# A change to a kernel

A Trainium2 kernel in Tile. Each change is traced through the code before it is run; then its result is given, and at the end why.

## The inputs

From the reference program:

~~~python
D_MODEL = 1024
BATCH = 1
SEQ = 512
DEPTH = 2
CHUNK = 64
N_MIXERS = 2
HEAD_SIZE = 64
N_HEADS = D_MODEL // HEAD_SIZE
D_FF = 4 * D_MODEL
CONV_WIDTH = 3
D_DECAY_LORA = 64
D_AAA_LORA = 64
D_MV_LORA = 32
D_GATE_LORA = 160
N_CONV_LAYERS = (DEPTH + 1) // 2
N_RWKV_LAYERS = DEPTH // 2
N_VRES = max(N_RWKV_LAYERS - 1, 0)
N_MOD = 6
NORM_EPS = 1e-6
GN_EPS = 64e-5
N_A_LAYERS = DEPTH // 2
N_B_LAYERS = DEPTH - N_A_LAYERS
GDN_HEADS = 8
GDN_DK = 128
GDN_DV = 128
GDN_KDIM = GDN_HEADS * GDN_DK
GDN_VDIM = GDN_HEADS * GDN_DV
QKV_DIM = 2 * GDN_KDIM + GDN_VDIM
GDN_PROJ_DIM = QKV_DIM + GDN_VDIM + 2 * GDN_HEADS
CONV_WIDTH_2 = 4
SB_HEADS = 8
SB_DH = D_MODEL // SB_HEADS
SB_DIM = SB_HEADS * SB_DH
Q_BLOCK = 128
D_FF_2 = -(-8 * D_MODEL // (3 * 256)) * 256
EPS = 1e-6
_drawn_inputs = setup_inputs
def setup_inputs(seed=0):
    out = dict(first_inputs(seed))
    for name, value in second_inputs(seed + 1).items():
        if name != "x":
            out[name + "_2"] = value
    return out
def setup_inputs(seed=0):
    import zlib
    import numpy as np
    out = dict(_drawn_inputs(seed))
    spreads = {}
    factors = {'rw_w1': 8.0,
     'rw_w2': 8.0,
     'rw_a0': 7.363,
     'rw_a1': 7.137,
     'rw_a2': 7.176,
     'rw_k_k': 2.97,
     'rw_ln_w': 7.011,
     'rw_ln_b': 8.0,
     'attn_norm_2': 5.245,
     'ffn_norm_2': 5.213,
     'gdn_o_gain_2': 8.0,
     'kv_norm_2': 24.507,
     'k_gain_2': 24.186,
     'sb_q_gain_2': 23.656}
    for name, (base, spread) in spreads.items():
        noise = np.random.default_rng([zlib.crc32(name.encode()), seed]).standard_normal(out[name].shape)
        drawn = base * np.exp(spread * noise) if base else spread * noise
        out[name] = __import__('jax').numpy.asarray(drawn.astype(out[name].dtype))
    for name, factor in factors.items():
        out[name] = (out[name] * factor).astype(out[name].dtype)
    return out
~~~

## The kernel

This version passes the check below. Parts that the changes do not touch are left out, as marked.

~~~python
from contextlib import ExitStack
import numpy as np
import concourse.bass as bass
import concourse.tile as tile
from concourse import mybir
from concourse._compat import with_exitstack
F32 = mybir.dt.float32
F32R = mybir.dt.float32r
AF = mybir.ActivationFunctionType
ALU = mybir.AluOpType
P = 128
S = 512
D = 1024
KD = 8
# ... lines 15 to 33 left out
VEC = {n: i * KD for i, n in enumerate(_vec_names())}
NVEC = len(VEC) * KD
VEC_OG = NVEC
VEC_KG = NVEC + 1
VEC_QG = NVEC + 2
NVEC += 3
CST = {}
_c = 0
# ... lines 42 to 48 stand in the diff
NCST = _c
def _consts():
    c = np.zeros((P, NCST), np.float32)
    i = np.arange(P)
    def put(n, a):
        o, w = CST[n]
        c[:, o:o + w] = a
    blk = (i[:, None] // 64) == (i[None, :] // 64)
    put("ident", np.eye(P))
    put("bd1", blk)
    put("hsel", blk[:, ::64])
    put("bdc", np.eye(P) - blk / 64.0)
    put("bdm", blk / 64.0)
    put("strict_bd", blk & (i[:, None] < i[None, :]))
    put("incl_st", (i[:, None] % 64) <= i[None, :64])
    put("addm", np.where(i[None, :] >= i[:, None], 0.0, NEG))
# ... lines 65 to 74 stand in the diff
    kt = k // P
    return np.ascontiguousarray(w.reshape(kt, P, m // bc, bc).transpose(2, 1, 0, 3)).reshape(m // bc, P, kt * bc)
def _cols(*ws, width=P):
    n = ws[0].shape[1] // width
    return np.concatenate([w[:, j * width:(j + 1) * width] for j in range(n) for w in ws], axis=1)
def _feat(v):
    return np.asarray(v).reshape(KD, P).T
def layout(I):
    I = {k: np.asarray(v) for k, v in I.items()}
    A = {}
    A["x"] = np.ascontiguousarray(I["x"][0].T.reshape(KD, P, S).transpose(1, 0, 2))
    vec = np.zeros((P, NVEC), np.float32)
    def put(n, v):
        vec[:, VEC[n]:VEC[n] + KD] = _feat(v)
# ... lines 89 to 126 left out
        sl = slice(m * P, (m + 1) * P)
# ... lines 128 to 154 left out
NRAW = 4
NSPL = 2
PSB = {"mm": 2, "pA": 2, "pB": 2, "pC": 1, "pO": 1}
class Ctx:
    pass
class Kern:
    def __init__(self, ctx, tc, A, out):
        self.ctx, self.tc, self.nc, self.A, self.out = ctx, tc, tc.nc, A, out
        self.const = ctx.enter_context(tc.tile_pool(name="const", bufs=1))
        self.wp = ctx.enter_context(tc.tile_pool(name="wp", bufs=3))
        self.pp = ctx.enter_context(tc.tile_pool(name="pp", bufs=1, space=bass.MemoryType.PSUM))
# ... lines 166 to 179 left out
    def C(self, n):
        if n in self.fill:
            return self.fill[n][:, :]
        o, w = CST[n]
        return self.cst[:, o:o + w]
    def V(self, n, k=None):
        o = VEC[n]
        return self.vec[:, o:o + KD] if k is None else self.vec[:, o + k:o + k + 1]
    def phase(self, name):
        st = ExitStack()
        self.tmp = st.enter_context(self.tc.tile_pool(name="t" + name, bufs=2))
        return st
    def t(self, pool, tag, shape=(P, S), dt=F32, bufs=None):
        if tag in ("c0", "c1", "c2"):
            bufs = 1
        return pool.tile(list(shape), dt, tag=tag, name=tag, bufs=bufs)
    def ps(self, tag):
        return self.pp.tile([P, S], F32, tag=tag, name=tag, bufs=PSB[tag])
    def psa(self, tag="pA"):
        return self.ps("pA")
    def psm(self):
        return self.ps("mm")
    def wstream(self, src, kt=KD):
        nc = self.nc
        for ap in src:
            raw = self.t(self.wp, "raw", (P, KD, P), F32, NRAW)
            rv = raw[:, :kt, :]
            nc.sync.dma_start(rv, ap.rearrange("p (k c) -> p k c", k=kt))
            yield self.wsplit(rv, kt)
    def wsplit(self, rv, kt=KD, n=P):
        hi = self.t(self.wp, "whi", (P, KD, P), F32R, NSPL)[:, :kt, :n]
        lo = self.t(self.wp, "wlo", (P, KD, P), F32R, NSPL)[:, :kt, :n]
        self.split(rv, hi, lo)
        return hi, lo
    def mm(self, w, ahi, alo, ps=None, kt=KD, start=True, stop=True, msz=P):
        nc = self.nc
        hi, lo = w
# ... lines 217 to 227 left out
        ps = [self.psm(), self.psm()]
# ... lines 229 to 234 left out
    def tiles(self, ws, n, ahi, alo):
        for p in self.mm2(ws, ahi, alo):
            yield p
        for _ in range(n - 2):
            yield self.mm(next(ws), ahi, alo)
    def pmul(self, out, a, b, op=ALU.mult):
        self.nc.gpsimd.tensor_tensor(out, a, b, op)
# ... lines 242 to 245 left out
        hi = [self.t(pool, f"{tag}h{k}", (P, S), F32R, bufs) for k in range(n)]
        lo = [self.t(pool, f"{tag}l{k}", (P, S), F32R, bufs) for k in range(n)]
# ... lines 248 to 252 left out
        self.last_act = nc.scalar.activation(e, c, AF.Silu)
# ... lines 254 to 258 left out
        for kk in range(2):
# ... lines 260 to 268 left out
        ps = self.psa("adaps")
# ... lines 270 to 274 left out
        for _ in range(n):
# ... lines 276 to 286 left out
    def rstd(self, ps, eps, out=None, scale=-0.5, tag="t1"):
        nc = self.nc
        l = self.t(self.tmp, tag)
        nc.scalar.activation(l, ps, AF.Ln, bias=self.C(eps))
        r = out if out is not None else self.t(self.tmp, "t2" if tag == "t1" else "c2")
        nc.scalar.activation(r, l, AF.Exp, scale=scale)
        return r
# ... lines 294 to 296 left out
        nc.scalar.activation(t, r, AF.Square, scale=float(np.sqrt(0.5)))
        nc.vector.scalar_tensor_tensor(t, ps, eps, t, ALU.add, ALU.mult)
        nc.vector.scalar_tensor_tensor(r, t, 1.5, r, ALU.subtract, ALU.mult, reverse0=True)
        return r
    def norm_rstd(self, out=None):
        ps = self.psa("normps")
# ... lines 303 to 307 left out
        sh, sc = self.mod[i][3 * j], self.mod[i][3 * j + 1]
        G = self.t(self.tmp, "G", (P, KD))
        nc.vector.scalar_tensor_tensor(G, sc, 1.0, self.V(f"norm_g{i}{j}"), ALU.add, ALU.mult)
        hi, lo = (None, None) if keep is not None else self.acts(pool, tag)
# ... lines 312 to 321 left out
        hi, lo = self.acts(pool, tag)
# ... lines 323 to 326 left out
    def add_x(self, ps, m, gate=None, last=None):
# ... lines 328 to 335 left out
        nc, A = self.nc, self.A
# ... lines 337 to 370 left out
        ws = self.tiles(self.wstream([self.A[name][b] for b in range(8)]), 8, yh, yl)
# ... lines 372 to 374 left out
    def out_proj2(self, name, pool, tag, Y, gate=None):
        src = self.A[name]
# ... lines 377 to 383 left out
        raw = self.t(self.wp, "raw", (P, KD, P), F32, NRAW)
        self.nc.sync.dma_start(raw, src[:, :, n * P:].rearrange("b p c -> p b c"))
        hi, lo = self.wsplit(raw)
# ... lines 387 to 391 left out
        nc, A = self.nc, self.A
# ... lines 393 to 419 left out
            down(3, prev)
    def table(self, after=None, name="natural_log_exp_and_others"):
        if after is None:
            self.nc.scalar.preload_act_table_set(name)
# ... lines 424 to 499 stand in the diff
                self.rwkv_proj(pool, scr, mr, nrm)
            yk = outer.enter_context(tc.tile_pool(name="ry", bufs=1))
            Y = [self.t(yk, f"y{k}") for k in range(KD)]
            with self.phase("rb"), tc.tile_pool(name="rb", bufs=1) as pool:
                self.table(self.last_act)
                omk = self.t(pool, "omk", (P, KD))
                nc.vector.tensor_scalar(omk, self.V("k_a"), -1.0, 1.0, ALU.mult, ALU.add)
                one65 = self.t(pool, "one65", (P, 8, 65))
# ... lines 508 to 522 stand in the diff
    def rwkv_proj(self, pool, scr, mr, nrm):
        nc, A = self.nc, self.A
        tt, stt, ts = nc.vector.tensor_tensor, nc.vector.scalar_tensor_tensor, nc.vector.tensor_scalar
        act = nc.scalar.activation
        def T(tag, shape=(P, S), bufs=1):
            return self.t(pool, tag, shape, F32, bufs)
        rr = self.norm_rstd()
        sh, scl = self.mod[1][0], self.mod[1][1]
        G = self.t(self.tmp, "G", (P, KD))
# ... lines 532 to 549 left out
        def lora(j, c0, ns, ps, start=True, stop=True):
# ... lines 551 to 570 left out
        def kout(m, ps):
# ... lines 572 to 574 left out
            sq = self.t(self.tmp, "t0")
            act(sq, t, AF.Square, scale=self.V("k_k", m))
            pk = self.psa()
            for c in range(4):
                nc.tensor.matmul(pk[:, 2 * c:2 * c + 2], sq[:, c * P:(c + 1) * P], self.C("hsel"), start=True, stop=True)
            ts(nrm[:, m, :], pk[:, 0:8], 1e-24, None, ALU.max)
        def w2(m, c0):
            raw = self.t(self.wp, "raw", (P, KD, P), F32, NRAW).rearrange("p k c -> p (k c)")[:, :256]
            nc.sync.dma_start(raw, A["l2"][m][:, c0:c0 + 256])
# ... lines 584 to 589 stand in the diff
                ps = self.psa("lo2")
# ... lines 591 to 597 stand in the diff
            ps = self.psa("lo2")
            for q, (a, b) in enumerate(((wh, Tg[0]), (wh, Tg[1]), (wl, Tg[0]))):
                nc.tensor.matmul(ps, a[:, 0:P], b, start=q == 0, stop=False)
            nc.vector.tensor_copy(wh[64:96, P:], wl[64:96, P:].bitcast(F32))
            nc.tensor.matmul(ps, wh[0:96, P:], Tg2[0:96, :], start=False, stop=True)
            t = self.t(self.tmp, "t2")
# ... lines 604 to 606 left out
        ws = self.tiles(self.wstream(wk), 8, *mr)
        for m in range(2):
            kout(m, next(ws))
        pw = self.ps("pB")
        lora(1, 0, (P,), (pw,), stop=False)
        kout(2, next(ws))
        lora(4, P, (P,), (pw,), start=False)
        kout(3, next(ws))
        Tw, Ta = small(AF.Tanh, pw[0:64, :]), small(AF.Copy, pw[64:P, :])
        pg, pg2 = self.ps("pB"), self.ps("pC")
# ... lines 617 to 625 left out
        nc.scalar.copy(Tg2[0:32, :], t[0:32, :])
        nc.scalar.copy(Tg2[64:96, :], t[0:32, :])
        tt(Tg2[32:64, :], t[0:32, :], Tg2[0:32, :].bitcast(F32), ALU.subtract)
        mix(3, mv)
        for m in range(5, 8):
            lora2(2 * m - 10)
            lora2(2 * m - 9)
# ... lines 633 to 639 stand in the diff
        for m in range(KD):
            t = self.t(self.tmp, "t2")
# ... lines 642 to 791 stand in the diff
                                                                   space=bass.MemoryType.DRAM) as dp:
            rb = self.t(pool, "rfin")
            self.norm_rstd(rb)
            fa = self.t(pool, "fa", (P, KD))
            nc.vector.tensor_tensor(fa, self.V("final_g"), self.V("attn_norm0"), ALU.mult)
            ah, al = self.gained(pool, lambda k: fa[:, k:k + 1], "a")
# ... lines 798 to 800 left out
            r12 = self.t(pool, "r12")
# ... lines 802 to 813 left out
                nc.tensor.matmul(pt[:, c * 16:(c + 1) * 16], ab[:, c * P:(c + 1) * P], self.C("ident")[:16, :16],
                                 start=True, stop=True)
# ... lines 816 to 827 left out
            pt = self.psa("gt")
# ... lines 829 to 831 left out
            ngc = self.t(pool, "ngc", (P, 4, 8))
            gc = pt[:, 0:32].rearrange("p (c h) -> p c h", c=4)
            nc.scalar.activation(ngc, gc, AF.Copy, scale=-1.0)
            kdc = self.t(pool, "kdc", (P, 4, 8))
            nc.vector.tensor_tensor(kdc, pt[:, 32:64].rearrange("p (c h) -> p c h", c=4), ngc, ALU.add)
            nc.scalar.activation(kdc, kdc, AF.Exp)
            pr = self.psa("gr")
            for c in range(4):
                nc.tensor.matmul(pr[0:8, c * P:(c + 1) * P], g[:, c, :], self.C("tri_incl"), start=True, stop=True)
            gcr = self.t(pool, "gcr", (8, S))
            nc.scalar.copy(gcr, pr[0:8, :])
            ber = self.t(pool, "ber", (8, S))
            self.sigmoid(ber, ab[0:8, :])
            rows = dp.tile([2, 8, S], F32, name="rows")
            nc.sync.dma_start(rows[0], gcr)
# ... lines 847 to 859 stand in the diff
        e = self.t(pool, tag, shape)
        nc.scalar.activation(e, z, AF.Abs)
        nc.scalar.activation(e, e, AF.Exp, scale=-1.0)
        nc.scalar.activation(e, e, AF.Ln, bias=self.C("one"))
        nc.vector.scalar_tensor_tensor(out, z, 0.0, e, ALU.max, ALU.add)
        return e
    def sigmoid(self, e, c, eng=None):
        nc = self.nc
        n = e.shape[0]
        (eng or nc.gpsimd).tensor_scalar(e, c, -40.0, None, ALU.max)
        nc.scalar.activation(e, e, AF.Exp, scale=-1.0)
        nc.scalar.activation(e, e, AF.Ln, bias=self.C("one")[:n])
        nc.scalar.activation(e, e, AF.Exp, scale=-1.0)
    def silu(self, pool, c):
# ... lines 874 to 880 stand in the diff
            return self.t(pool, tag, shape, F32, bufs)
        def v3(a):
            return a.rearrange("p (c t) -> p c t", c=4)
        gcb, beb = T("gcb"), T("beb")
        nc.sync.dma_start(gcb, rows[0, hd:hd + 1, :].to_broadcast([P, S]))
        nc.sync.dma_start(beb, rows[1, hd:hd + 1, :].to_broadcast([P, S]))
# ... lines 887 to 890 left out
        for c in range(4):
            nc.scalar.activation(Dm[:, c * P:(c + 1) * P], gcb[:, c * P:(c + 1) * P], AF.Exp,
                                 bias=ngc[:, c, hd:hd + 1])
        s = {}
        for t in "qkv":
# ... lines 896 to 904 left out
            if t != "v":
# ... lines 906 to 909 left out
                rr = self.rstd(pn, "eps6")
                stt(c, c, 128.0 ** -0.5 if t == "q" else 1.0, rr, ALU.mult, ALU.mult)
        ps = self.mm(next(ws), ah, al)
# ... lines 913 to 918 left out
        LT, At = T("LT"), T("At", bufs=2)
        pk, pq = self.psa("pk"), self.psa("pq")
        for c in range(4):
            sl = slice(c * P, (c + 1) * P)
            nc.tensor.matmul(pk[:, sl], k[:, sl], kb[:, sl], start=True, stop=True)
            nc.tensor.matmul(pq[:, sl], k[:, sl], q[:, sl], start=True, stop=True)
        tt(At, pq, Dm, ALU.mult)
        tt(v3(Dm), v3(Dm), self.C("strict")[:, None, :].to_broadcast([P, 4, P]), ALU.mult)
        stt(LT, pk, -1.0, Dm, ALU.mult, ALU.mult)
        pk, pv = self.psa("pkt"), self.psa("pvt")
# ... lines 929 to 936 stand in the diff
            nc.scalar.activation(bv[:, sl], pv[:, sl], AF.Copy, scale=beta[:, c, hd:hd + 1])
# ... lines 938 to 944 stand in the diff
            sl = slice(c * P, (c + 1) * P)
            pp = self.ps("pC")
            pr, pu, pS = pp[:, 0:P], pp[:, P:2 * P], pp[:, 2 * P:3 * P]
            if c > 0:
                nc.tensor.matmul(pr, ke[:, sl], Sst, start=True, stop=True)
                rhs = T("rhs", (P, P), 2)
                tt(rhs, bv[:, sl], pr, ALU.subtract)
# ... lines 952 to 954 left out
            U = T("U", (P, P), 2)
            nc.scalar.copy(U, pu)
            if c < 3:
                nc.tensor.matmul(pS, kd[:, sl], U, start=True, stop=True)
                Sn = T("S", (P, P), 2)
# ... lines 960 to 970 left out
        sq = self.t(self.tmp, "c1")
        nc.scalar.activation(sq, o, AF.Square)
        pn = self.ps("pC")
        nc.tensor.matmul(pn, self.C("ones128"), sq, start=True, stop=True)
        rr = self.rstd(pn, "eps6", tag="c1")
        tt(o, o, rr, ALU.mult)
        stt(o, o, self.vec[:, VEC_OG:VEC_OG + 1], z, ALU.mult, ALU.mult)
    def ffn(self, i, last=False):
        nc, A = self.nc, self.A
# ... lines 980 to 1019 left out
        nc, A, tc = self.nc, self.A, self.tc
# ... lines 1021 to 1035 left out
    def sb_head(self, pool, h, ws, ka, qa, rb, qg, O):
        nc = self.nc
        tt, stt = nc.vector.tensor_tensor, nc.vector.scalar_tensor_tensor
        def T(tag, shape=(P, S), bufs=1):
            return self.t(pool, tag, shape, F32, bufs)
        def normed(ps, tag, gain):
            a = T(tag, bufs=2)
            tt(a, ps, rb, ALU.mult)
            sq = self.t(self.tmp, "t0")
            nc.scalar.activation(sq, a, AF.Square)
            pn = self.psa("pn")
            nc.tensor.matmul(pn, self.C("ones128"), sq, start=True, stop=True)
            rr = self.refine(self.rstd(pn, "eps6"), pn, 1e-6)
            stt(a, a, gain, rr, ALU.mult, ALU.mult)
            return a
        R = self.t
        k = normed(self.mm(next(ws), *ka), "sk", self.vec[:, VEC_KG:VEC_KG + 1])
        ps = self.mm(next(ws), *ka)
        v = T("sv")
        tt(v, ps, rb, ALU.mult)
        q = normed(self.mm(next(ws), *qa), "sq", qg)
# ... lines 1057 to 1063 stand in the diff
        acc = None
        att = [None] * 4
        ones, suf = self.sbc
        for i in range(3, -1, -1):
            n = S - i * P
            sl = slice(i * P, S)
            pz = self.ps("pB")
# ... lines 1071 to 1078 left out
            pc = self.ps("pC")
# ... lines 1080 to 1108 left out
        order = [(i, j, b) for i in range(2) for j in jord for b in range(4)]
# ... lines 1110 to 1162 left out
~~~

## The check

Each version is built for the chip and then run in the instruction-level simulator with its race detector on. The run must end, and the outputs must be finite and agree with the reference within bounds. A version can fail by a data race, a semaphore race, a deadlock, NaN or inf, wrong values, a read of memory that it has not written, or a refusal by the build. The simulator fills memory that was never written with NaN and refuses most reads of bytes that still belong to an earlier tile. Tile gives a tile its slot at its first write; tiles of one tag take their slots in the order in which the code first writes them, while other ready work may be reordered; a deadlock over slots is found when the kernel is built.

## Change 1, to the kernel above

~~~diff
--- before.py
+++ after.py
@@ -42,7 +42,7 @@
 for _n, _w in (
     ("ident", 128), ("bd1", 128), ("hsel", 2), ("bdc", 128), ("bdm", 128),
     ("strict_bd", 128), ("incl_st", 64), ("addm", 128), ("strict", 128), ("tri_incl", 128), ("suffix", 128),
-    ("lv16", 128), ("lv32", 128), ("lv64", 128),
+    ("lv2", 128), ("lv4", 128), ("lv8", 128), ("lv16", 128), ("lv32", 128), ("id64", 64), ("lc1", 64),
     ):
     CST[_n] = (_c, _w)
     _c += _w
@@ -65,10 +65,14 @@
     put("strict", i[:, None] < i[None, :])
     put("tri_incl", i[:, None] <= i[None, :])
     put("suffix", i[:, None] > i[None, :])
-    for b in (16, 32, 64):
+    for b in (1, 2, 4, 8, 16, 32):
         same = (i[:, None] // (2 * b)) == (i[None, :] // (2 * b))
         m = same & ((i[:, None] // b) % 2 == 1) & ((i[None, :] // b) % 2 == 0)
-        put(f"lv{b}", m)
+        if b > 1:
+            put(f"lv{b}", m)
+        else:
+            put("lc1", m.T[:, :64] + m.T[:, 64:])
+    put("id64", np.eye(P)[:, :64] + np.eye(P)[:, 64:])
     return c
 def _blocks(w, bc=P):
     k, m = w.shape
@@ -424,76 +428,60 @@
         else:
             with self.tc.issue_after(after.ins):
                 self.nc.scalar.preload_act_table_set(name)
-    def inv_scratch(self, dp, n, bufs=2):
-        nc = self.nc
-        sc = []
-        z = self.t(self.wp, "raw", (P, KD, P), F32, NRAW).rearrange("p k c -> p (k c)")[:, :129]
-        nc.gpsimd.memset(z, 0.0)
-        for i in range(bufs):
-            d1 = dp.tile([n * 129 * P], F32, name=f"ivd{i}")
-            d2 = dp.tile([n * 129 * P], F32, name=f"ive{i}")
-            nc.sync.dma_start(d2[:].rearrange("(n p c) -> p n c", n=n, p=P), z[:, None, :].to_broadcast([P, n, 129]))
-            sc.append((d1, d2))
-        return sc
-    def tri_inv(self, pool, sc, LT, n, top):
+    def inv_steps(self, pool, L1, LT, LB, n, XF, top, bufs=2):
         nc = self.nc
         tt = nc.vector.tensor_tensor
-        d1, d2 = sc
-        def diag(d):
-            return d[:].rearrange("(u z) -> u z", z=2064)[:, 0:2048].rearrange("u (r k) -> u r k", k=P)[:, :, 0:16]
-        def full(d):
-            return d[:].rearrange("(c z) -> c z", z=129 * P)[:, 0:P * P].rearrange("c (p k) -> p c k", k=P)
-        nm = 8 * n
-        nc.sync.dma_start(full(d1), LT)
-        M = self.t(pool, "ivM", (nm, 16, 16))
-        nc.sync.dma_start(M, diag(d1))
-        X16 = self.t(pool, "ivX16", (nm, 16, 16))
-        T16 = self.t(pool, "ivT16", (nm, 16, 16))
-        nc.gpsimd.memset(X16, 0.0)
-        nc.gpsimd.memset(X16.rearrange("p i j -> p (i j)")[:, 0:256:17], 1.0)
-        for j in range(15):
-            k = 15 - j
-            self.pmul(T16[:, :k, :j + 1], M[:, j, j + 1:][:, :, None].to_broadcast([nm, k, j + 1]),
-                      X16[:, j, :j + 1][:, None, :].to_broadcast([nm, k, j + 1]))
-            self.pmul(X16[:, j + 1:, :j + 1], X16[:, j + 1:, :j + 1], T16[:, :k, :j + 1], ALU.add)
-        nc.sync.dma_start(diag(d2), X16)
-        X = self.t(pool, "ivX", (P, n, P), bufs=2 if top == 32 else 1)
-        nc.sync.dma_start(X, full(d2))
-        XT = self.t(pool, "ivXT", (P, n, P), bufs=2)
-        def flip():
-            nc.vector.transpose(XT.rearrange("p n c -> p (n c)"), X.rearrange("p n c -> p (n c)"))
-        flip()
-        b = 16
-        while b <= top:
-            msk = self.C(f"lv{b}")[:, None, :].to_broadcast([P, 4, P])
-            for h in range(0, n, 4):
-                def prod(lhsT, rhs, o):
-                    ps = self.ps("pB").rearrange("p (n c) -> p n c", n=4)
-                    for q in range(4):
-                        nc.tensor.matmul(ps[:, q], lhsT[:, h * (lhsT is not T) + q], rhs[:, o + q], start=True, stop=True)
-                    return ps
-                T = None
-                pt = prod(LT, X, h)
-                T = self.t(pool, "ivT", (P, 4, P))
-                tt(T, pt, msk, ALU.mult)
-                if b > 16:
-                    p2 = prod(T, XT, h)
-                if b < top:
-                    p1 = prod(XT, T, 0)
-                    tt(X[:, h:h + 4], p1, X[:, h:h + 4], ALU.add)
-                if b > 16:
-                    tt(XT[:, h:h + 4], p2, XT[:, h:h + 4], ALU.add)
-            if b == 16:
-                flip()
+        X = self.t(pool, "ivX", (P, n, 64), bufs=bufs)
+        XT = self.t(pool, "ivXT", (P, n, 64), bufs=bufs)
+        def flip(o, i):
+            nc.vector.transpose(o.rearrange("p n c -> p (n c)"), i.rearrange("p n c -> p (n c)"))
+        def halves(ps):
+            v = ps.rearrange("p (e n c) -> p e n c", e=2, n=n)
+            return v[:, 0], v[:, 1]
+        self.pmul(XT, L1, self.C("id64")[:, None, :].to_broadcast([P, n, 64]), ALU.add)
+        flip(X, XT)
+        yield
+        yield
+        b = 2
+        while b <= 32:
+            pt, p2 = halves(self.ps("pB"))
+            msk = self.C(f"lv{b}").rearrange("p (h c) -> p h c", h=2)[:, None, :, :].to_broadcast([P, n, 2, 64])
+            T = self.t(pool, "ivT", (P, n, 2, 64))
+            for q in range(n):
+                nc.tensor.matmul(pt[:, q], LB[:, q], X[:, q], start=True, stop=True)
+            yield
+            tt(T, pt[:, :, None, :].to_broadcast([P, n, 2, 64]), msk, ALU.mult)
+            yield
+            for q in range(n):
+                nc.tensor.matmul(p2[:, q], T[:, q].rearrange("p h c -> p (h c)"), XT[:, q], start=True, stop=True)
+            yield
+            if b == 32 and top == 64:
+                p1, pe = halves(self.ps("pB"))
+                for q in range(n):
+                    nc.tensor.matmul(p1[0:64, q], XT[0:64, q], T[0:64, q, 0, :], start=True, stop=True)
+                tt(X[0:64], X[0:64], p1[0:64], ALU.add)
+            if b < 32:
+                tt(XT, XT, p2, ALU.add)
+                flip(X, XT)
+            else:
+                for h in range(2):
+                    pr = slice(64 * h, 64 * h + 64)
+                    tt(XF[pr, :, pr], XT[pr], p2[pr], ALU.add)
+            yield
             b *= 2
-        return XT
+        if top == 64:
+            for q in range(n):
+                nc.tensor.matmul(p1[64:P, q], LT[0:64, q, 64:P], X[0:64, q], start=True, stop=True)
+            nc.scalar.copy(X[64:P], p1[64:P])
+            for q in range(n):
+                nc.tensor.matmul(pe[0:64, q], X[64:P, q], XF[64:P, q, 64:P], start=True, stop=True)
+            nc.scalar.copy(XF[0:64, :, 64:P], pe[0:64])
     def rwkv(self):
         nc, A, tc = self.nc, self.A, self.tc
         with ExitStack() as outer:
             dp = outer.enter_context(tc.tile_pool(name="rd", bufs=1, space=bass.MemoryType.DRAM))
             scr = {n: [dp.tile([P, S], F32, name=f"s{n}{m}") for m in range(KD)] for n in "kvwag"}
             keep = outer.enter_context(tc.tile_pool(name="rk", bufs=1))
-            sc = self.inv_scratch(dp, 4)
             nrm = self.t(keep, "nrm", (P, KD, 8))
             mr = self.acts(keep, "mr")
             with self.phase("ra"), tc.tile_pool(name="ra", bufs=1) as pool:
@@ -508,15 +496,13 @@
                 nc.gpsimd.memset(one65, 1.0)
                 nc.gpsimd.memset(one65[:, :, 0:1], 0.0)
                 bds, q = {}, 0
-                for n in ("A", "B", "K", "V", "NB", "NK"):
-                    bds[n] = [self.t(pool, f"bd{n}{i}", (P, 4, 2, 64)) for i in range(1 if n in "BK" else 2)]
+                for n in ("A", "B", "K", "V", "NB", "NK", "X", "S", "U"):
+                    bds[n] = [self.t(pool, f"bd{n}{i}", (P, 1 if n in "SU" else 4, 2, 64))
+                              for i in range(1 if n in "BK" else 2)]
                     for z in bds[n]:
                         (nc.vector if q % 2 else nc.gpsimd).memset(z, 0.0)
                         q += 1
-                ws = self.tiles(self.wstream([A["rkv"][b] for b in range(8)]), 8, *mr)
-                self.nunit = 0
-                for m in range(KD):
-                    self.wkv_pair(pool, m, next(ws), scr, sc, bds, nrm, omk, one65, Y)
+                self.wkv(pool, self.wstream([A["rkv"][b] for b in range(8)]), mr, scr, bds, nrm, omk, one65, Y)
                 self.sqtag = "c0"
                 self.out_proj2("rwo", keep, "mr", Y, self.mod[1][2])
                 self.sqtag = "t0"
@@ -584,6 +570,7 @@
             hl = [self.t(pool, f"l2{x}", (P, 256), F32R, 2) for x in "hl"]
             self.split(raw, *hl)
             return hl
+        sig = []
         def lora2(m):
             wh, wl = w2(m, 0)
             for nm, T2, c0 in (("w", Tw, 0), ("a", Ta, P)):
@@ -591,7 +578,7 @@
                 nc.tensor.matmul(ps, wh[:, c0:c0 + P], T2, start=True, stop=False)
                 nc.tensor.matmul(ps, wl[0:64, c0:c0 + P], T2[0:64, :], start=False, stop=True)
                 t = self.t(self.tmp, "t1")
-                self.last_act = act(t, ps, AF.Sigmoid, bias=self.V(nm + "0", m))
+                sig.append(act(t, ps, AF.Sigmoid, bias=self.V(nm + "0", m)))
                 nc.sync.dma_start(scr[nm][m], t)
         def gate2(m):
             wh, wl = w2(m, 256)
@@ -633,7 +620,10 @@
             kout(m, next(ws))
         lora2(6)
         lora2(7)
-        self.last_act = act(nrm[:, :, :], nrm[:, :, :], AF.Sqrt)
+        with ExitStack() as es:
+            for i in sig:
+                es.enter_context(self.tc.issue_after(i.ins))
+            self.last_act = act(nrm[:, :, :], nrm[:, :, :], AF.Sqrt)
         nc.vector.reciprocal(nrm[:, :, :], nrm[:, :, :])
         ws = self.tiles(self.wstream(wv), 8, *mv)
         mix(0, mr)
@@ -642,150 +632,277 @@
             nc.scalar.copy(t, next(ws))
             nc.sync.dma_start(scr["v"][m], t)
             gate2(m)
-    def wkv_pair(self, pool, m, rps, scr, sc, bds, nrm, omk, one65, Y):
-        nc = self.nc
-        tt, stt = nc.vector.tensor_tensor, nc.vector.scalar_tensor_tensor
-        act = nc.scalar.activation
+    def wkv(self, pool, ws, mr, scr, bds, nrm, omk, one65, Y):
+        nc = self.nc
+        tt, stt, ts = nc.vector.tensor_tensor, nc.vector.scalar_tensor_tensor, nc.vector.tensor_scalar
+        act, mmul = nc.scalar.activation, nc.tensor.matmul
         DEC = float(np.exp(-0.5))
+        pr, un, wq = {}, {}, [next(ws)]
         def T(tag, shape=(P, S), bufs=1):
             return self.t(pool, tag, shape, F32, bufs)
         def v3(t):
             return t.rearrange("p (c t) -> p c t", c=8)
         def f2(t):
             return t.rearrange("p c t -> p (c t)")
-        k, a, v = T("ldk"), T("lda", bufs=2), T("ldv", bufs=2)
-        lw = T("ldw", (P, 8, 65))
-        nc.gpsimd.memset(lw[:, :, 0:1], 0.0)
-        nc.sync.dma_start(lw[:, :, 1:65], v3(scr["w"][m][:]))
-        for t, n in ((k, "k"), (a, "a"), (v, "v")):
-            nc.sync.dma_start(t, scr[n][m])
-        r = T("rr")
-        nc.scalar.copy(r, rps)
-        cs, cm = T("cs", (P, 8, 65)), T("cm", (P, 8, 65))
-        nc.vector.tensor_tensor_scan(f2(cs), f2(one65), f2(lw), 0.0, ALU.mult, ALU.add)
-        tt(cm, cs, cs[:, :, 32:33].to_broadcast([P, 8, 65]), ALU.subtract)
-        ep, em = cs, lw[:, :, 1:65]
-        act(ep, cm, AF.Exp, scale=-DEC)
-        act(em, cm[:, :, 1:65], AF.Exp, scale=DEC)
-        fc = T("fc", (P, 8), 2)
-        tt(fc[:, 0:7], cm[:, 0:7, 64], cm[:, 1:8, 0], ALU.subtract)
-        act(fc[:, 0:7], fc[:, 0:7], AF.Exp, scale=-DEC)
-        pn = self.psa()
-        nb = T("nb")
-        nv = nrm[:, m, :][:, :, None].to_broadcast([P, 8, 64])
-        nc.scalar.copy(v3(nb), nv)
-        for c in range(4):
-            sl = slice(c * P, (c + 1) * P)
-            nc.tensor.matmul(pn[:, sl], nb[:, sl], self.C("ident"), start=True, stop=True)
-        kk = nb
-        stt(kk, k, self.V("k_k", m), pn, ALU.mult, ALU.mult)
-        k2 = T("k2", bufs=2)
-        act(k2, a, AF.Identity, scale=self.V("k_a", m), bias=omk[:, m:m + 1])
-        tt(k2, k2, k, ALU.mult)
-        ar = T("ar", (P, 8, 2, 64), 2)
-        stt(ar[:, :, 0, :], v3(kk), -1.0, ep[:, :, 0:64], ALU.mult, ALU.mult)
-        tt(ar[:, :, 1, :], v3(r), ep[:, :, 1:65], ALU.mult)
-        bo = r
-        stt(bo, r, self.V("r_k", m), k2, ALU.mult, ALU.mult)
-        pb = self.psa("pb")
-        nc.tensor.matmul(pb, self.C("bd1"), bo, start=True, stop=True)
-        bov = T("bov", bufs=2)
-        tt(bov, pb, v, ALU.mult)
-        tt(a, kk, a, ALU.mult)
-        tt(v3(a), v3(a), em, ALU.mult)
-        tt(v3(k2), v3(k2), em, ALU.mult)
-        yps = self.ps("pO")
-        st = None
-        for u in range(2):
-            st = self.wkv_half(pool, u, a, k2, v, ar, fc, sc, bds, yps, st)
-        g = T("ldg")
-        nc.sync.dma_start(g, scr["g"][m])
-        y = self.t(self.tmp, "c0")
-        nc.scalar.copy(y, yps)
-        pc = self.ps("pC")
-        nc.tensor.matmul(pc, self.C("bdc"), y, start=True, stop=True)
-        sq = self.t(self.tmp, "c1")
-        act(sq, pc, AF.Square)
-        yc = self.t(self.tmp, "c0")
-        nc.scalar.copy(yc, pc)
-        pv = self.ps("pC")
-        nc.tensor.matmul(pv, self.C("bdm"), sq, start=True, stop=True)
-        rr = self.rstd(pv, "epsg", tag="c1")
-        tt(yc, yc, rr, ALU.mult)
-        act(yc, yc, AF.Identity, bias=self.V("ln_b", m), scale=self.V("ln_w", m))
-        self.pmul(yc, yc, bov, ALU.add)
-        self.pmul(Y[m], g, yc)
-    def wkv_half(self, pool, u, a, k2, v, ar, fc, sc, bds, yps, Sb):
-        nc = self.nc
-        tt, stt, ts = nc.vector.tensor_tensor, nc.vector.scalar_tensor_tensor, nc.vector.tensor_scalar
-        def T(tag, shape=(P, S), bufs=1):
-            return self.t(pool, tag, shape, F32, bufs)
-        def v3(t):
-            return t.rearrange("p (c t) -> p c t", c=8)
-        un = self.nunit
-        self.nunit += 1
-        bd = {n: b[un % len(b)] for n, b in bds.items()}
-        c4 = slice(4 * u, 4 * u + 4)
-        def diag(n, src):
+        def diag(u, n, src):
+            z = bds[n][u % len(bds[n])]
             for h in range(2):
-                pr = slice(64 * h, 64 * h + 64)
-                (nc.scalar.copy if h else nc.vector.tensor_copy)(bd[n][pr, :, h, :], src[pr])
-        LT, MakT = T("LT", (P, 4, P), 2), T("MakT", (P, 4, P), 3)
-        MrbT, MrkT = T("MrbT", (P, 4, 64), 3), T("MrkT", (P, 4, 64), 3)
-        sbd4 = self.C("strict_bd").rearrange("p (h t) -> p h t", h=2)[:, None, :, :].to_broadcast([P, 4, 2, 64])
-        inc4 = self.C("incl_st")[:, None, :].to_broadcast([P, 4, 64])
-        for n, src, dA, dR in (("B", a, LT, MrbT), ("K", k2, MakT, MrkT)):
-            diag(n, v3(src)[:, c4, :])
-            pg = self.psa("pg")
+                p = slice(64 * h, 64 * h + 64)
+                (nc.scalar.copy if h else nc.vector.tensor_copy)(z[p, :, h, :], src[p])
+            return z.rearrange("p c h t -> p c (h t)")
+        def proj(m):
+            hi, lo = wq.pop()
+            ps = pr[m, "r"] = self.psm()
+            for k in range(KD):
+                if k == 4 and m < KD - 1:
+                    wq.append(next(ws))
+                for j, (a, b) in enumerate(((hi, mr[0]), (hi, mr[1]), (lo, mr[0]))):
+                    mmul(ps, a[:, k, :], b[k], start=k == 0 and j == 0, stop=k == KD - 1 and j == 2)
+                    yield
+        def factors(m):
+            k, a, v = T("ldk"), T("lda", bufs=2), T("ldv", bufs=2)
+            lw = T("ldw", (P, 8, 65))
+            nc.gpsimd.memset(lw[:, :, 0:1], 0.0)
+            nc.sync.dma_start(lw[:, :, 1:65], v3(scr["w"][m][:]))
+            for t, n in ((k, "k"), (a, "a"), (v, "v")):
+                nc.sync.dma_start(t, scr[n][m])
+            yield
+            yield
+            nb = T("nb")
+            nc.scalar.copy(v3(nb), nrm[:, m, :][:, :, None].to_broadcast([P, 8, 64]))
+            cs = T("cs", (P, 8, 65))
+            nc.vector.tensor_tensor_scan(f2(cs), f2(one65), f2(lw), 0.0, ALU.mult, ALU.add)
+            mid = T("mid", (P, 8))
+            nc.vector.tensor_copy(mid, cs[:, :, 32])
+            yield
+            pn = self.psa()
             for c in range(4):
-                nc.tensor.matmul(pg[:, c * P:(c + 1) * P], bd[n][:, c].rearrange("p h t -> p (h t)"),
-                                 ar[:, 4 * u + c].rearrange("p a t -> p (a t)"), start=True, stop=True)
-            p4 = pg.rearrange("p (c a t) -> p c a t", c=4, a=2)
-            tt(dA.rearrange("p c (h t) -> p c h t", h=2), p4[:, :, 0:1, :].to_broadcast([P, 4, 2, 64]), sbd4, ALU.mult)
-            tt(dR, p4[:, :, 1, :], inc4, ALU.mult)
-        XT = self.tri_inv(pool, sc[un % 2], LT, 4, 32)
-        diag("A", ar[:, c4, 0, :])
-        for src, n in ((a, "NB"), (k2, "NK"), (v, "V")):
-            pt = self.psa("pt")
-            for c in range(2):
-                nc.tensor.matmul(pt[:, c * P:(c + 1) * P], src[:, (2 * u + c) * P:(2 * u + c + 1) * P],
-                                 self.C("ident"), start=True, stop=True)
-            p4 = pt[:, 0:256].rearrange("p (c h f) -> p c h f", c=2, h=2)
-            for e in range(2):
+                nc.tensor.transpose(pn[:, c * P:(c + 1) * P], nb[:, c * P:(c + 1) * P], self.C("ident"))
+            yield
+            self.pmul(cs, cs, mid[:, :, None].to_broadcast([P, 8, 65]), ALU.subtract)
+            kk = nb
+            stt(kk, k, self.V("k_k", m), pn, ALU.mult, ALU.mult)
+            k2 = T("k2", bufs=2)
+            act(k2, a, AF.Identity, scale=self.V("k_a", m), bias=omk[:, m:m + 1])
+            yield
+            yield
+            self.pmul(k2, k2, k)
+            fc = T("fc", (P, 8), 2)
+            tt(fc[:, 0:7], cs[:, 0:7, 64], cs[:, 1:8, 0], ALU.subtract)
+            ep = lw
+            act(ep, cs, AF.Exp, scale=-DEC)
+            yield
+            yield
+            em = cs[:, :, 1:65]
+            act(fc[:, 0:7], fc[:, 0:7], AF.Exp, scale=-DEC)
+            act(em, em, AF.Exp, scale=DEC)
+            self.pmul(a, kk, a)
+            ar = T("ar", (P, 8, 2, 64), 2)
+            stt(ar[:, :, 0, :], v3(kk), -1.0, ep[:, :, 0:64], ALU.mult, ALU.mult)
+            yield
+            yield
+            self.pmul(v3(a), v3(a), em)
+            r = T("rr")
+            nc.scalar.copy(r, pr.pop((m, "r")))
+            yield
+            yield
+            tt(ar[:, :, 1, :], v3(r), ep[:, :, 1:65], ALU.mult)
+            yield
+            yield
+            stt(r, r, self.V("r_k", m), k2, ALU.mult, ALU.mult)
+            yield
+            pb = self.psa("pb")
+            mmul(pb, self.C("bd1"), r, start=True, stop=True)
+            yield
+            self.pmul(v3(k2), v3(k2), em)
+            bov = T("bov", bufs=2)
+            tt(bov, pb, v, ALU.mult)
+            pr[m] = a, k2, v, ar, fc, bov
+            yield
+            yield
+            yield from gram(2 * m, a, k2, ar)
+            for _ in range(8):
+                yield
+            yield from gram(2 * m + 1, a, k2, ar)
+        def gram(u, a, k2, ar):
+            c4 = slice(4 * (u % 2), 4 * (u % 2) + 4)
+            sbd4 = self.C("strict_bd").rearrange("p (h t) -> p h t", h=2)[:, None, :, :].to_broadcast([P, 4, 2, 64])
+            inc4 = self.C("incl_st")[:, None, :].to_broadcast([P, 4, 64])
+            LT, MakT = T("LT", (P, 4, P), 2), T("MakT", (P, 4, P), 3)
+            MrbT, MrkT = T("MrbT", (P, 4, 64), 3), T("MrkT", (P, 4, 64), 3)
+            L1 = T("L1", (P, 4, 64), 2)
+            for n, src, dA, dR in (("B", a, LT, MrbT), ("K", k2, MakT, MrkT)):
+                z = diag(u, n, v3(src)[:, c4, :])
+                yield
+                pg = self.psa("pg")
+                for c in range(4):
+                    mmul(pg[:, c * P:(c + 1) * P], z[:, c], ar[:, c4][:, c].rearrange("p a t -> p (a t)"),
+                         start=True, stop=True)
+                yield
+                p4 = pg.rearrange("p (c a t) -> p c a t", c=4, a=2)
+                if n == "B":
+                    tt(L1, p4[:, :, 0, :], self.C("lc1")[:, None, :].to_broadcast([P, 4, 64]), ALU.mult)
+                tt(dA.rearrange("p c (h t) -> p c h t", h=2), p4[:, :, 0:1, :].to_broadcast([P, 4, 2, 64]), sbd4,
+                   ALU.mult)
+                tt(dR, p4[:, :, 1, :], inc4, ALU.mult)
+                yield
+                yield
+            un[u] = LT, L1, MakT, MrbT, MrkT
+        def inverse(u):
+            LT, L1 = un[u][:2]
+            XF = bds["X"][u % 2].rearrange("p c h t -> p c (h t)")
+            yield from self.inv_steps(pool, L1, LT, LT, 4, XF, 32, 1)
+        def copies(u):
+            a, k2, v, ar = pr[u // 2][:4]
+            un[u, "A"] = diag(u, "A", ar[:, 4 * (u % 2):4 * (u % 2) + 4, 0, :])
+            V = un[u, "V"] = T("V", (P, 4, 64), 2)
+            yield
+            for src, n in ((a, "NB"), (k2, "NK"), (v, "V")):
+                pt = self.psa("pt")
+                z = bds[n][u % 2]
+                for c in range(2):
+                    o, i = pt[:, c * P:(c + 1) * P], src[:, (2 * (u % 2) + c) * P:(2 * (u % 2) + c + 1) * P]
+                    if n == "V":
+                        mmul(o, i, self.C("bdc"), start=True, stop=True)
+                    else:
+                        nc.tensor.transpose(o, i, self.C("ident"))
+                yield
+                p4 = pt[:, 0:256].rearrange("p (c h f) -> p c h f", c=2, h=2)
+                for e in range(2):
+                    for h in range(2):
+                        p, pe = slice(64 * h, 64 * h + 64), p4[64 * e:64 * e + 64, :, h, :]
+                        nc.scalar.copy(z[p, e::2, h, :], pe)
+                        if n == "V":
+                            nc.scalar.copy(V[p, e::2, :], pe)
+                yield
+                yield
+                yield
+        def chain(u):
+            MakT, MrbT, MrkT = un[u][2:]
+            ar, fc = pr[u // 2][3:5]
+            V, A = un[u, "V"], un[u, "A"]
+            XF, VB, NB, NK = (bds[n][u % 2].rearrange("p c h t -> p c (h t)") for n in ("X", "V", "NB", "NK"))
+            if u % 2 == 0:
+                pr["y", u // 2] = self.ps("pO")
+                pr["S"] = None
+            yps = pr["y", u // 2]
+            late = []
+            for c in range(4):
+                cg = 4 * (u % 2) + c
+                pp = self.ps("pC")
+                pr1, pu, pS = pp[:, 0:64], pp[:, 64:P], pp[:, P:P + 64]
+                if cg > 0:
+                    S0, S0b = pr["S"]
+                    mmul(pr1, A[:, c], S0, start=True, stop=False)
+                mmul(pr1, MakT[:, c], V[:, c], start=cg == 0, stop=True)
+                yield
+                rhs = T("rhs", (P, 64), 2)
+                nc.scalar.copy(rhs, pr1)
+                yield
+                mmul(pu, XF[:, c], rhs, start=True, stop=True)
+                yield
+                U, Ub = T("U", (P, 64), 2), bds["U"][cg % 2][:, 0]
+                nc.vector.tensor_copy(U, pu)
                 for h in range(2):
-                    nc.scalar.copy(bd[n][64 * h:64 * h + 64, e::2, h, :], p4[64 * e:64 * e + 64, :, h, :])
-        bdm = {n: bd[n].rearrange("p c h t -> p c (h t)") for n in ("A", "V", "NB", "NK")}
-        for c in range(4):
-            cg = 4 * u + c
-            pp = self.ps("pC")
-            pr1, pu, pS = pp[:, 0:P], pp[:, P:2 * P], pp[:, 2 * P:3 * P]
-            if cg > 0:
-                nc.tensor.matmul(pr1, bdm["A"][:, c], Sb, start=True, stop=False)
-            nc.tensor.matmul(pr1, MakT[:, c], bdm["V"][:, c], start=cg == 0, stop=True)
-            rhs = T("rhs", (P, P), 2)
-            nc.scalar.copy(rhs, pr1)
-            nc.tensor.matmul(pu, XT[:, c], rhs, start=True, stop=True)
-            U = T("U", (P, P), 2)
-            nc.vector.tensor_copy(U, pu)
-            if cg < 7:
-                nc.tensor.matmul(pS, bdm["NK"][:, c], bdm["V"][:, c], start=True, stop=False)
-                nc.tensor.matmul(pS, bdm["NB"][:, c], U, start=False, stop=True)
+                    nc.scalar.copy(Ub[64 * h:64 * h + 64, h], pu[64 * h:64 * h + 64])
                 f = fc[:, cg:cg + 1]
-                Sn = T("S", (P, P), 2)
+                if 0 < cg < 7:
+                    Sf = T("Sf", (P, 64))
+                    act(Sf, S0, AF.Copy, scale=f)
+                yield
+                if cg < 7:
+                    mmul(pS, NK[:, c], V[:, c], start=True, stop=False)
+                    mmul(pS, NB[:, c], U, start=False, stop=True)
+                def out(c=c, cg=cg, Ub=Ub, S0b=S0b if cg else None):
+                    yo = yps[:, cg * 64:(cg + 1) * 64]
+                    mmul(yo, VB[:, c], MrkT[:, c], start=True, stop=False)
+                    if cg > 0:
+                        mmul(yo, S0b, ar[:, cg, 1, :], start=False, stop=False)
+                    mmul(yo, Ub.rearrange("p h t -> p (h t)"), MrbT[:, c], start=False, stop=True)
+                late.append(out)
                 if cg > 0:
-                    Sf = T("Sf", (P, P), 2)
-                    nc.scalar.activation(Sf, Sb, AF.Copy, scale=f)
-                    stt(Sn, pS, f, Sf, ALU.mult, ALU.add)
-                else:
-                    ts(Sn, pS, f, None, ALU.mult)
-            yo = yps[:, cg * 64:(cg + 1) * 64]
-            nc.tensor.matmul(yo, bdm["V"][:, c], MrkT[:, c], start=True, stop=False)
-            if cg > 0:
-                nc.tensor.matmul(yo, Sb, ar[:, cg, 1, :], start=False, stop=False)
-            nc.tensor.matmul(yo, U, MrbT[:, c], start=False, stop=True)
-            if cg < 7:
-                Sb = Sn
-        return Sb
+                    while late:
+                        late.pop(0)()
+                yield
+                if cg < 7:
+                    Sn = T("S", (P, 64), 2)
+                    if cg > 0:
+                        stt(Sn, pS, f, Sf, ALU.mult, ALU.add)
+                    else:
+                        ts(Sn, pS, f, None, ALU.mult)
+                    Snb = bds["S"][cg % 2][:, 0]
+                    for h in range(2):
+                        nc.scalar.copy(Snb[64 * h:64 * h + 64, h], Sn[64 * h:64 * h + 64])
+                    pr["S"] = Sn, Snb.rearrange("p h t -> p (h t)")
+                yield
+        def norm(m):
+            yps, bov = pr["y", m], pr[m][5]
+            g = T("ldg")
+            nc.sync.dma_start(g, scr["g"][m])
+            sq = self.t(self.tmp, "c1")
+            act(sq, yps, AF.Square)
+            yield
+            yield
+            yield
+            pv = self.psm()
+            mmul(pv, self.C("bdm"), sq, start=True, stop=True)
+            yield
+            rr = self.rstd(pv, "epsg", tag="c1")
+            yield
+            yield
+            yc = self.t(self.tmp, "c0")
+            tt(yc, yps, rr, ALU.mult)
+            act(yc, yc, AF.Identity, bias=self.V("ln_b", m), scale=self.V("ln_w", m))
+            yield
+            yield
+            self.pmul(yc, yc, bov, ALU.add)
+            yield
+            yield
+            self.pmul(Y[m], g, yc)
+        tc = self.tc
+        seen = len(nc.cur_bb.bb.instructions)
+        last = {}
+        engines = (nc.tensor.engine, nc.vector.engine, nc.scalar.engine, nc.gpsimd.engine)
+        nosync = mybir.DependencyInfo(mybir.DependencyClass.NoSync, mybir.DependencyReason.DATA)
+        def step(g):
+            if g is None:
+                return None
+            return g if next(g, self) is not self else None
+        NU = 2 * KD
+        W = 12
+        G = C = K = I = R = N = None
+        projs = [proj(m) for m in range(KD)]
+        for s in range(-2 * W - 5 - 24, NU * W + 8):
+            u, o = s // W, s % W
+            if o == 0:
+                C = chain(u) if 0 <= u < NU else None
+                K = copies(u + 1) if 0 <= u + 1 < NU else None
+                I = inverse(u + 1) if 0 <= u + 1 < NU else None
+                if u % 2 == 0 and u >= 2:
+                    N = norm(u // 2 - 1)
+            if (s + 29) % 24 == 0 and 0 <= (s + 29) // 24 < KD:
+                G = factors((s + 29) // 24)
+            I = step(I)
+            C = step(C)
+            N = step(N)
+            G = step(G)
+            K = step(K)
+            I = step(I)
+            C = step(C)
+            K = step(K)
+            N = step(N)
+            G = step(G)
+            if (s + 49) % 24 == 0 and 0 <= (s + 49) // 24 < KD:
+                R = projs[(s + 49) // 24]
+            R = step(R)
+            ins = nc.cur_bb.bb.instructions
+            for i in ins[seen:]:
+                if i.engine in engines:
+                    p = last.get(i.engine)
+                    if p is not None:
+                        tc.add_manual_dep(i, p, nosync, reason="slot order")
+                    last[i.engine] = i.name
+            seen = len(ins)
     def gdn(self):
         nc, A, tc = self.nc, self.A, self.tc
         with self.phase("gd"), tc.tile_pool(name="gd", bufs=1) as pool, tc.tile_pool(name="gdd", bufs=1,
@@ -847,13 +964,15 @@
             nc.sync.dma_start(rows[1], ber)
             O = [self.t(pool, f"o{k}") for k in range(KD)]
             ws = self.wstream([A["gin"][b] for b in range(32)])
-            sc = self.inv_scratch(dp, 4)
+            xf = [self.t(pool, f"xf{i}", (P, 4, P)) for i in range(2)]
+            for z in xf:
+                nc.gpsimd.memset(z, 0.0)
             pads = {t: [self.t(pool, f"pad{t}{i}", (P, S + 3)) for i in range(1)] for t in "qkv"}
             for t in "qkv":
                 for pdt in pads[t]:
                     nc.gpsimd.memset(pdt[:, 0:3], 0.0)
             for hd_ in range(8):
-                self.gdn_head(pool, hd_, ws, ah, al, r12, pads, rows, sc[hd_ % 2], beta, ngc, kdc, O)
+                self.gdn_head(pool, hd_, ws, ah, al, r12, pads, rows, xf[hd_ % 2], beta, ngc, kdc, O)
             self.out_proj2("gout", pool, "a", O)
     def softplus(self, out, z, pool, tag, shape, zlin=None):
         nc = self.nc
@@ -874,7 +993,7 @@
         e = self.t(self.tmp, "t2")
         self.sigmoid(e, c)
         self.nc.vector.tensor_tensor(c, c, e, ALU.mult)
-    def gdn_head(self, pool, hd, ws, ah, al, r12, pads, rows, sc, beta, ngc, kdc, O):
+    def gdn_head(self, pool, hd, ws, ah, al, r12, pads, rows, XT, beta, ngc, kdc, O):
         nc = self.nc
         tt, stt, ts = nc.vector.tensor_tensor, nc.vector.scalar_tensor_tensor, nc.vector.tensor_scalar
         def T(tag, shape=(P, S), bufs=1):
@@ -929,8 +1048,8 @@
         kd, bv = T("kd", bufs=2), T("bv", bufs=2)
         for c in range(4):
             sl = slice(c * P, (c + 1) * P)
-            nc.tensor.matmul(pk[:, sl], k[:, sl], self.C("ident"), start=True, stop=True)
-            nc.tensor.matmul(pv[:, sl], v[:, sl], self.C("ident"), start=True, stop=True)
+            nc.tensor.transpose(pk[:, sl], k[:, sl], self.C("ident"))
+            nc.tensor.transpose(pv[:, sl], v[:, sl], self.C("ident"))
         for c in range(4):
             sl = slice(c * P, (c + 1) * P)
             nc.scalar.activation(kd[:, sl], pk[:, sl], AF.Copy, scale=kdc[:, c, hd:hd + 1])
@@ -938,7 +1057,14 @@
         tt(q, q, egb, ALU.mult)
         ke = T("ke", bufs=2)
         tt(ke, kb, egb, ALU.mult)
-        XT = self.tri_inv(pool, sc, v3(LT), 4, 64)
+        LB = T("LB", (P, 4, P))
+        self.pmul(LB, v3(LT), self.C("bd1")[:, None, :].to_broadcast([P, 4, P]))
+        L1 = T("L1", (P, 4, 64))
+        for h in range(2):
+            pr = slice(64 * h, 64 * h + 64)
+            tt(L1[pr], v3(LT)[pr, :, pr], self.C("lc1")[pr, None, :].to_broadcast([64, 4, 64]), ALU.mult)
+        for _ in self.inv_steps(pool, L1, v3(LT), LB, 4, XT, 64):
+            pass
         po = self.ps("pO")
         Sst = None
         for c in range(4):
@@ -1057,7 +1183,7 @@
         pv = self.psa("pv")
         for c in range(4):
             sl = slice(c * P, (c + 1) * P)
-            nc.tensor.matmul(pv[:, sl], v[:, sl], self.C("ident"), start=True, stop=True)
+            nc.tensor.transpose(pv[:, sl], v[:, sl], self.C("ident"))
         vn = T("vn", bufs=2)
         nc.scalar.copy(vn, pv)
         po = self.ps("pO")
~~~

### Trace

1. Hunks in order.
 - Constants: `lv64` goes; `lv2`, `lv4`, `lv8`, `id64` and `lc1` come; +384 columns, 1536 B.
 - `inv_scratch` and `tri_inv` (DRAM bounces, 16-row substitution) become the generator `inv_steps`, using `ivX`, `ivXT`, `ivT`, PSUM `pB` and an output `XF`.
 - `rwkv`: adds block buffers `X`, `S`, `U` and calls `wkv`.
 - `lora2` and Sqrt: sigmoids are collected in `sig`, with one `issue_after` each.
 - `wkv`: generators `proj`, `factors`, `gram`, `inverse`, `copies`, `chain`, `norm`, interleaved by `s`, with NoSync edges per engine.
 - `gdn`: adds `xf`, `LB`, `L1`; matmuls with `ident` become transposes, in `sb_head` as well.

2. Algebra of the inverse. `XT = L1 + id64`, where `lc1` keeps row even, column odd, so XT = I + Lᵀ on 2x2 blocks. `matmul(pt[:, q], LB[:, q], X[:, q])` gives L·X per head, as LB is block diagonal. The mask `lv{b}` is zero outside the own 64 half, so T is the full 128x128 masked product. `p2 = TᵀXT` is the transposed update, the same form as the removed `prod(T, XT, h)`. At b=16 blocks grow to 32, so the 32x32 VectorE transpose in `flip` is still complete. At b=32 there is no flip, and the two diagonal halves go to XF. The algebra holds.

3. Top 64, for gdn. Is X[0:64] the full inverse before use? `p1[0:64] = XT[0:64]ᵀ T` uses XT as the b=16 round left it, and `tt(X[0:64], X[0:64], p1[0:64], ALU.add)` completes it. Then p1[64:P] = L21·X11 and pe = (L21·X11)ᵀ·X22ᵀ, which is X21ᵀ. The remaining quarter of XF stays at the memset zero. `LB` is cut by `bd1`, while `LT` keeps its off-diagonal block for p1.

4. PSUM in that tail. p1 and pe share one bank, with row tiles 0 and 64. The Trainium skill on PSUM says writes from different row tiles into one bank × quadrant can collide. Here pe needs `nc.scalar.copy(X[64:P], p1[64:P])`, which needs the p1 matmuls, so a data dependency separates them. Closed by that copy.

5. Step times in `wkv`. Each generator except `proj` takes two steps per s. `proj(m)` starts at 24m-49, yields 24 times and issues its last matmul at 24m-26. `factors(m)` starts at 24m-29; its copy of `pr.pop((m, "r"))` is segment 11, at 24m-24. For m=0: last matmul at -26, copy at -24, so the bank is complete when read.

6. Does `un[u]` exist when read? `gram(2m)` sets it in segment 27, s=24m-16; `inverse(2m)` starts at 24m-12. `gram(2m+1)` sets it at 24m-8; `inverse(2m+1)` starts at 24m. `pr[m]` is set at 24m-21, before `copies(2m)` at 24m-12. The last inverse update is segment 22 of 24, before `chain` in the next block reads XF.

7. Slots with two or three buffers.
 - LT(2m+2) is first written at 24m+5; LT(2m) was last read before 24m.
 - LT(2m+3) comes at 24m+13, after inverse(2m+1) at about 24m+9.
 - MakT(2m+3) comes at 24m+15, MrbT(2m+3) at 24m+13; chain(2m) ended at 24m+11.
 - fc(m+2) comes at 24m+22; its last reader is at 24m+20.
 - ar(m+2) comes at 24m+23 in the first G step; the last `out` is in the first C step of that s, and C precedes G.

8. Does `bov` deadlock? bov(m+2) is written by VectorE at 24m+27 in the first G step. bov(m) is last read by `self.pmul(yc, yc, bov, ALU.add)`, norm segment 9, at 24m+28. So the write waits for an instruction emitted later, on GpSimd. That pmul needs the `act(yc, ...)` of 24m+27, emitted in the N step before G. Its preceding GpSimd instruction is the `pmul(v3(k2), ...)` of segment 17, before the bov write. No visible GpSimd work lies between, and the weight split falls at 24m+35. The pmul does not depend on the bov write, so there is no cycle.

9. `pO`, one buffer. chain(2m+2) starts at 24m+24, but its first `out` is in segment 11 at 24m+29. norm(m) last reads yps at 24m+27 with `tt(yc, yps, rr, ALU.mult)`. The PE write waits on work emitted before it.

10. `mm`, two buffers. `pv` is taken at 24m+25: one slot holds the projection begun at 24m+23, the other was freed by the r copy at 24m+24. `pA`: `factors` and `copies` each hold one live tile. `pC`: each `pp` is read out before the next c. In `pB`, p2 follows pt through T.

11. Accumulation groups. The pr1 pair, the pS pair and the three yo matmuls are each emitted without a yield between members, and the NoSync edges keep PE order. A `start=True` clears a bank's bits, but only after the previous group in that bank has ended. No partial sum is lost.

12. Chain values. With U and S now 64 wide, the Ub and Snb copies fill only the diagonal blocks, and the zeros come from the memsets. `out` binds c, cg, Ub and S0b by default arguments, so the delayed cg=0 call uses its own values. Ub for cg=1 is the other buffer. fc column 7 is never read.

13. Norm without the `bdc` matmul: `copies` now makes V through `bdc`, so V is centred over each head's features. U, S and y are linear in V along that axis, so yps is already centred. `bov` uses raw v. Equal up to rounding.

14. In-place work in `factors`: `ep = lw` is written after the scan; fc reads cs before `act(em, em, AF.Exp, scale=DEC)`. lw column 0 is memset anew per m. The row order holds.

15. Tail: norm(7) starts at s=192 and needs 11 of 16 steps before s=199. `proj` takes 8 weights, with `m < KD - 1` guarding the last.

16. Space. rwkv drops about 13 KiB of inverse tiles and `cm`, and adds about 14 KiB in all, less smaller `rhs`, `U`, `S` and `Sf`; no growth there. gdn grows by about 2 KiB plus 1.5 KiB of constants; its total cannot be formed from the printed lines.

17. Legality. GpSimd touches only SBUF in the new pmuls; each VectorE op has at most one PSUM input; partition starts are 0 or 64 and match. fp32 transposes write fp32 PSUM. The edge `add_manual_dep(i, p, ...)` ties each instruction to its predecessor on one engine, provided i is the dependent end.

18. Weighing. No fault was found. The riskiest access is the bov(m+2) write, closed because the bov(m) pmul depends only on earlier work. Residual risk is the edge direction and gdn space. The forecast is that the version passes.

Verdict before the run: it passes the check (chance of passing: 80 in 100).

### Result

The version passed the check.

## Why change 1 passed

A near version failed with a data race:

~~~text
PsumBankConflict: PSUM bank conflict (core 0): Activation READ(pO_6772) and the earlier PE WRITE(pO_6299) both use PSUM bank 7, partitions 0-31, and nothing orders them: the earlier instruction is PE instruction #3294 and engine Activation is only synchronized with PE instructions through #3291.
Prior Instruction I-6759 :  PE Matmult out=[dt.float32@pO_6299_set+448:[[512, 128], [1, 64]]] in=[dt.float32@ar_6072_set+960:[[1024, 128], [1, 64]], dt.float32@bdS0_5996_set:[[128, 128], [1, 128]]] start_tensor_calc=False stop_tensor_calc=False tile_size=(128, 128) tile_position=(0, 0)  update:S[PE_49]+=2
[cut]
~~~

From that version to this one:

~~~diff
--- before.py
+++ after.py
@@ -784,7 +784,7 @@
             XF, VB, NB, NK = (bds[n][u % 2].rearrange("p c h t -> p c (h t)") for n in ("X", "V", "NB", "NK"))
             if u % 2 == 0:
-                pr["y"] = self.ps("pO")
+                pr["y", u // 2] = self.ps("pO")
                 pr["S"] = None
-            yps = pr["y"]
+            yps = pr["y", u // 2]
             late = []
             for c in range(4):
@@ -837,5 +837,5 @@
                 yield
         def norm(m):
-            yps, bov = pr["y"], pr[m][5]
+            yps, bov = pr["y", m], pr[m][5]
             g = T("ldg")
             nc.sync.dma_start(g, scr["g"][m])
~~~

The easiest place to break is the handover of `pO`. At s=24m+24 both `chain(2m+2)` and `norm(m)` begin, and `C = step(C)` runs before `N = step(N)`. The chain's first segment therefore requests a new `pO` tile before `norm` looks up its own. `pr["y", u // 2] = self.ps("pO")` and `yps, bov = pr["y", m], pr[m][5]` keep the finished pair's tile reachable. Its Square and the later `tt(yc, yps, rr, ALU.mult)` then depend on the `out` matmuls. The next pair's first `out` is emitted only at 24m+29, after the last read at 24m+27.

In the near version a single key `pr["y"]` was overwritten first, so `norm` took a tile nobody had written. The message fits: Activation reads `pO_6772`, while PE wrote `pO_6299` at offset 448 = 7·64 with `bdS0`, the state matmul of cg=7. The Activation read is likely `act(sq, yps, AF.Square)`; the printed part names only its engine and tile. Reading the new tile gives no dependency on the old tile's matmuls, so Activation was synchronized only through #3291, short of #3294.

The deciding rule is the message's: two engines on one PSUM bank and quadrant need an order. The Trainium skill on PSUM agrees.

The trace in hindsight. The forecast was right. Step 17 is false where it says that partition starts match: in `copies`, `nc.scalar.copy(z[p, e::2, h, :], pe)` writes from partition 64h and reads from partition 64e, and these differ when e and h differ. The removed `wkv_half` made the same copies, and the pass shows no fault in them. Step 15 is loose: the 16 steps of norm(7) run through s=199, not before it, and the 11 that it needs end at s=197. No step that the forecast rests on is false. Step 9 came nearest to missing a fault: its 24m+24, 24m+27 and 24m+29 recount correctly, and they show that the next pair's PE writes come after the last read. It took for granted that `norm(m)` holds pair m's tile; the lookup `pr["y", m]`, against a chain that has already requested the next tile, was never tested, and that is the near version's fault. The pass settles for this build the two doubts left in step 18, the direction of `add_manual_dep(i, p, ...)`, which was a guess, and gdn space, which rested on left-out lines. Collisions on a chip were not run.

To carry over. When generators that share a dictionary are interleaved, check for each key whether a producer's first step replaces the entry before the consumer of the previous round has looked it up, apart from checking slot order.
